# A change to a kernel

A Trainium2 kernel in raw Bass. Each change is traced through the code before it is run; then its result is given, and at the end why.

## The inputs

From the reference program:

~~~python
D_MODEL = 1024
BATCH = 1
SEQ = 1024
DEPTH = 1
D_MIX = D_MODEL
RWKV_HEAD = 64
RWKV_HEADS = 8
RWKV_WIDTH = RWKV_HEADS * RWKV_HEAD
DECAY_LORA = 64
ICLR_LORA = 64
GATE_LORA = 128
MLA_HEADS = 8
MLA_NOPE = 64
MLA_ROPE = 32
MLA_V = 64
MLA_WIDTH = MLA_HEADS * MLA_V
Q_LORA = 384
KV_LORA = 256
ROPE_BASE = 10000.0
ATTN_BLOCK = 128
D_FF = 4 * D_MODEL
ALPHA = (2 * DEPTH) ** 0.25
BETA = (8 * DEPTH) ** -0.25
LN_EPS = 1e-5
RMS_EPS = 1e-6
GN_EPS = 64e-5
RWKV_SPLITS = [RWKV_WIDTH, RWKV_WIDTH, RWKV_WIDTH, DECAY_LORA, ICLR_LORA, GATE_LORA]
MLA_SPLITS = [Q_LORA, KV_LORA, MLA_ROPE]
RWKV_COLS = sum(RWKV_SPLITS)
MLA_COLS = sum(MLA_SPLITS)
IN_COLS = RWKV_COLS + MLA_COLS
kernel_name = "hymba_rwkv7_mla_deepnorm_layer"
_drawn_inputs = setup_inputs
def setup_inputs(seed: int = 0) -> dict:
    key = jax.random.key(seed)
    ks = jax.random.split(key, 26)
    f32 = jnp.float32
    nrm = lambda k, shape, s: jax.random.normal(k, shape, f32) * s
    L = DEPTH
    x = jax.random.normal(ks[0], (BATCH, SEQ, D_MODEL), f32)
    offset = jax.random.randint(ks[1], (BATCH, 1), 0, 4096, dtype=jnp.int32)
    positions = (offset + jnp.arange(SEQ, dtype=jnp.int32)[None, :]).astype(jnp.int32)
    return {
        "x": x,
        "positions": positions,
        "w_in": nrm(ks[2], (L, D_MODEL, IN_COLS), D_MODEL ** -0.5),
        "shift_mu": jax.random.uniform(ks[3], (L, RWKV_COLS), f32),
        "decay_w0": jax.random.uniform(ks[4], (L, RWKV_WIDTH), f32, -5.0, 1.0),
        "decay_w2": nrm(ks[5], (L, DECAY_LORA, RWKV_WIDTH), 0.1),
        "iclr_a0": nrm(ks[6], (L, RWKV_WIDTH), 0.5),
        "iclr_a2": nrm(ks[7], (L, ICLR_LORA, RWKV_WIDTH), 0.1),
        "gate_g2": nrm(ks[8], (L, GATE_LORA, RWKV_WIDTH), GATE_LORA ** -0.5),
        "k_k": 0.85 + nrm(ks[9], (L, RWKV_WIDTH), 0.05),
        "k_a": 1.0 + nrm(ks[10], (L, RWKV_WIDTH), 0.05),
        "r_k": nrm(ks[11], (L, RWKV_HEADS, RWKV_HEAD), 0.1),
        "lnx_g": 1.0 + nrm(ks[12], (L, RWKV_WIDTH), 0.1),
        "lnx_b": nrm(ks[13], (L, RWKV_WIDTH), 0.01),
        "q_norm_g": 1.0 + nrm(ks[14], (L, Q_LORA), 0.1),
        "w_uq": nrm(ks[15], (L, Q_LORA, MLA_HEADS * (MLA_NOPE + MLA_ROPE)), Q_LORA ** -0.5),
        "kv_norm_g": 1.0 + nrm(ks[16], (L, KV_LORA), 0.1),
        "w_ukv": nrm(ks[17], (L, KV_LORA, MLA_HEADS * (MLA_NOPE + MLA_V)), KV_LORA ** -0.5),
        "w_out": nrm(ks[18], (L, D_MIX, D_MODEL), BETA * D_MIX ** -0.5),
        "ln1_g": 1.0 + nrm(ks[19], (L, D_MODEL), 0.1),
        "ln1_b": nrm(ks[20], (L, D_MODEL), 0.01),
        "w_ffn1": nrm(ks[21], (L, D_MODEL, D_FF), D_MODEL ** -0.5),
        "w_ffn2": nrm(ks[22], (L, D_FF, D_MODEL), BETA * D_FF ** -0.5),
        "ln2_g": 1.0 + nrm(ks[23], (L, D_MODEL), 0.1),
        "ln2_b": nrm(ks[24], (L, D_MODEL), 0.01),
    }
def setup_inputs(seed=0):
    import zlib
    import numpy as np
    out = dict(_drawn_inputs(seed))
    spreads = {}
    factors = {'decay_w2': 5.632,
     'k_k': 61.592,
     'k_a': 17.667,
     'lnx_g': 8.275,
     'lnx_b': 64.0,
     'q_norm_g': 8.0,
     'kv_norm_g': 7.917,
     'ln1_b': 5.671,
     'ln2_b': 5.711}
    for name, (base, spread) in spreads.items():
        noise = np.random.default_rng([zlib.crc32(name.encode()), seed]).standard_normal(out[name].shape)
        drawn = base * np.exp(spread * noise) if base else spread * noise
        out[name] = __import__('jax').numpy.asarray(drawn.astype(out[name].dtype))
    for name, factor in factors.items():
        out[name] = (out[name] * factor).astype(out[name].dtype)
    return out
~~~

## The kernel

This version passes the check below. Parts that the changes do not touch are left out, as marked.

~~~python
from contextlib import ExitStack
import numpy as np
import concourse.bass as bass
from concourse import mybir
ALU = mybir.AluOpType
ACT = mybir.ActivationFunctionType
F32 = mybir.dt.float32
F32R = mybir.dt.float32r
I32 = mybir.dt.int32
AX_X = mybir.AxisListType.X
P = 128
D = 1024
S = 1024
KT = D // P
TT = S // P
HALF = 512
NH = 8
HD = 64
# ... lines 19 to 25 left out
DFF = 4096
# ... lines 27 to 60 left out
    def wait(self, n=None):
# ... lines 62 to 71 left out
    def at(self, name, kb, shape, dtype=F32):
        return self.nc.alloc_sbuf_tensor_at(name, shape, dtype, offset=BASE + int(kb * KB))
def sems(nc, ctx, *names):
    return [ctx.enter_context(nc.semaphore(n)) for n in names]
def project3(nc, outs, w_hi, w_lo, r_hi, r_lo, tiles):
    for kt in range(tiles):
# ... lines 78 to 96 left out
        last = nc.tensor.matmul(out[:, c, tt, :], square[:, tt * P:(tt + 1) * P], ones_block[:, 0:P:HD],
                                start=True, stop=True)
# ... lines 99 to 104 left out
def input_projection(nc, mem, k, t, x, w_in, positions):
    x_tok = mem.at("x_tok", 38 + 48, [P, TT, D])
    x_hi = mem.at("xT_hi", 118, [P, KT, S], F32R)
    x_lo = mem.at("xT_lo", 150, [P, KT, S], F32R)
# ... lines 109 to 111 left out
    hT, cols, ident, ps = k.hT, k.cols, k.ident, k.ps
# ... lines 113 to 120 left out
    dram = lambda name, shape: nc.dram_tensor(name, shape, F32, kind="Internal").ap()
# ... lines 122 to 146 left out
    LATENTS = ((T_CQ, QLT, C_QG, QL), (T_CKV, KVLT, C_KVG, KVL))
    Z, A_, W, X = 4, 6, 6, 4
    SUM_BANK = (0, 0, 2, 2)
# ... lines 150 to 159 left out
    sums = lambda c: ps[:, SUM_BANK[c], 0:RT * TT * 2].rearrange("p (c t h) -> p c t h", c=RT, t=TT)
# ... lines 161 to 164 left out
    with ExitStack() as ctx:
# ... lines 166 to 179 left out
        normed, latents_hi, latents_lo, up_in, up_hi = sems(
# ... lines 181 to 191 left out
        def _(sp):
# ... lines 193 to 260 left out
        def _(pe):
# ... lines 262 to 353 left out
        def _(act):
# ... lines 355 to 467 left out
        def _(dve):
# ... lines 469 to 530 left out
            def normalise(n):
                step.wait()
                tile0, tiles, gain, _ = LATENTS[n]
# ... lines 534 to 587 left out
            for g in range(2):
                cut = slice(g * HALF, (g + 1) * HALF)
# ... lines 590 to 620 left out
        def _(pool):
# ... lines 622 to 639 left out
def mla(nc, mem, k, t):
    input_projection(nc, mem, k, t, *k.layer_in)
    hT, ident, ones, ps = k.hT, k.ident, k.ones, k.ps
# ... lines 643 to 680 left out
    dram = lambda name, shape: nc.dram_tensor(name, shape, F32, kind="Internal").ap()
# ... lines 682 to 686 left out
    A, O = (0, 1), (6, 7)
# ... lines 688 to 705 left out
    STAGE = {name: (n % 2, n) for n, name in enumerate(STAGED)}
    def pieces(name):
        kind, i = name
        j, _ = STAGE[name]
        rows = ROPE if kind == "rope" else HD
        first = HD if kind == "rope" else 0
        heads = range(P // rows * i, P // rows * (i + 1))
        out = []
        for src, sets_, far in ((stage_hi[j], k_hi if kind == "key" else q_hi, 0),
                                (stage_lo[j], k_lo if kind == "key" else q_lo, 1)):
            for a, h in enumerate(heads):
                if h < SETS:
                    out.append((sets_[h][first:first + rows, :], src[rows * a:rows * a + rows, :]))
            left = [a for a, h in enumerate(heads) if h >= SETS]
            if left:
                dst = {"nope": nope_d, "rope": rope_d, "key": key_d}[kind][far]
                at = rows * heads[left[0]]
                n = rows * len(left)
                out.append((dst[at:at + n, :], src[P - n:P, :]))
        return out
# ... lines 726 to 728 left out
    def nth(what, b):
        names = [name for name, _ in TAKES]
        return sum(b in banks for _, banks in TAKES[:names.index(what)])
    with ExitStack() as ctx:
# ... lines 733 to 739 left out
        made = sems(nc, ctx, "b_made0", "b_made1", "b_made2")
# ... lines 741 to 753 left out
        def _(sp):
# ... lines 755 to 849 left out
        def _(pe):
# ... lines 851 to 864 left out
            def up(banks, w, i, first, tiles):
                cut = slice(i * P, (i + 1) * P)
# ... lines 867 to 1003 left out
        def _(act):
# ... lines 1005 to 1085 left out
        def _(dve):
# ... lines 1087 to 1115 left out
            def invert(h, n):
                cut = slice(P * n, P * (n + 1))
# ... lines 1118 to 1157 left out
        def _(pool):
# ... lines 1159 to 1179 left out
            def solve_steps(js):
                for j in js:
                    shape = [P, RT, j, SB - 1 - j]
                    part = outer[:, :, 0:j * (SB - 1 - j)].rearrange("p c (a b) -> p c a b", a=j)
# ... lines 1184 to 1205 left out
        at = tt % 4 * P
        last = nc.tensor.matmul(outs[tt // 4][:, at:at + P], wide[:, tt * P:(tt + 1) * P], ident[:], start=True, stop=True)
    return last
SB = 16
# ... lines 1210 to 1213 left out
def rwkv_chunks(nc, mem, k):
    ident, ps = k.ident, k.ps
    hT, cum, kk_all, beta, mask, merge = k.hT, k.cum_all, k.kk_all, k.beta_all, k.mask, k.own_merge
    at = [118.0]
# ... lines 1218 to 1233 left out
    inv_t, inv, low_t = ([first] + new(name, tile, copies=2)
# ... lines 1235 to 1239 left out
    prod = new("product", tile)
# ... lines 1241 to 1245 left out
    FIRST, LEVELS = 4, 2
# ... lines 1247 to 1253 left out
    with ExitStack() as ctx:
# ... lines 1255 to 1266 left out
        def _(sp):
            for n in range(4):
                part = slice(n * S // 4, (n + 1) * S // 4)
# ... lines 1270 to 1284 left out
        def _(pe):
# ... lines 1286 to 1411 left out
        def _(act):
# ... lines 1413 to 1456 left out
        def _(dve):
# ... lines 1458 to 1492 left out
            def invert_sums(n):
                part = slice(P * n, P * (n + 1))
                step.mark(V.reciprocal(k.att_sum[:, part], k.att_sum[:, part]))
            def last_head_split(n):
# ... lines 1497 to 1504 left out
                else:
                    src, part = slice(64 * (n - 2), 64 * (n - 1)), slice((n - 2) * HALF, (n - 1) * HALF)
# ... lines 1507 to 1535 left out
        def _(pool):
# ... lines 1537 to 1553 left out
def mix_ffn(nc, mem, k, t, out):
    ps, x1, ident = k.ps, k.x1, k.ident
    HK = KT // 2
    NU = DFF // (2 * P)
    NP = NU // 2
    LO, HI = slice(0, HALF), slice(HALF, S)
    dram = lambda name, shape: nc.dram_tensor(name, shape, F32, kind="Internal").ap()
    HIDDEN = ("h11", "h21", "h22", "s1", "s2", "s3", "s4")
    hid_d = {n: dram(f"hid_{n}", [P, NU, HALF]) for n in HIDDEN}
# ... lines 1563 to 1574 left out
    x_hi, x_lo = k.x1T_hi, k.x1T_lo
# ... lines 1576 to 1586 left out
    t_hi = {n: mem.at(f"t{n}_hi", 126 + 16 * (n - 2), [P, HK, HALF], F32R) for n in (2, 3, 4)}
    t_lo = {n: mem.at(f"t{n}_lo", 134 + 16 * (n - 2), [P, HK, HALF], F32R) for n in (2, 3, 4)}
    MOVING = {
# ... lines 1590 to 1597 left out
    STILL = {"p1": "a11", "p2": "a12", "p3": "s4", "p4": "a22", "p5": "s1", "p6": "s2", "p7": "s3"}
# ... lines 1599 to 1603 left out
    def quarters(kb, i, first=0):
        return landed[kb][:, i, first * HK:, :].rearrange("p (c k) m -> p c (k m)", k=HK)
# ... lines 1606 to 1610 left out
    def pieces(tag, *spec):
        made, where = [], {}
        for i, (names, raw, hi, lo) in enumerate(spec):
            shape = [P, len(names), HALF]
            if raw is None:
                raw = mem.at(f"w{tag}_{i}_raw", lo, shape)[:]
            made.append((raw, mem.at(f"w{tag}_{i}_hi", hi, shape, F32R), mem.at(f"w{tag}_{i}_lo", lo, shape, F32R)))
            where.update({n: (i, j) for j, n in enumerate(names)})
# ... lines 1619 to 1626 stand in the diff
                     (S12_, None, 46, 54), (S34_, None, 50, 58))
    third_set = pieces("2", (A12_, third[:, 0:2, :, :].rearrange("p c k m -> p c (k m)"), 190, 194),
                       (("a22",), third_a22[:].rearrange("p (c k) m -> p c (k m)", c=1), 182, 184),
                       (S12_, None, 198, 202), (S34_, None, 174, 178))
    wset = lambda u: (first_set, second_set, third_set)[u] if u < 3 else (even_set, odd_set)[u % 2]
    def raw_of(u, name):
        made, where = wset(u)
        i, j = where[name]
        return made[i][0][:, j, :]
    p1_sb = mem.at("p1_sb", 186, [P, HALF])
    u3_sb = mem.at("u3_sb", 66, [P, HALF])
    u2_sb = mem.at("u2_sb", 68, [P, HALF])
# ... lines 1639 to 1655 stand in the diff
    for r, (a, b, c, d) in enumerate(STAGE):
        pair = lambda name, kb, dt=F32: mem.at(f"stage{r}_{name}", kb, [P, 2, HALF], dt)
        stage.append({"a_raw": pair("a_raw", a), "a_lo": pair("a_lo", a, F32R), "a_hi": pair("a_hi", b, F32R),
                      "b_raw": pair("b_raw", c), "b_lo": pair("b_lo", c, F32R), "b_hi": pair("b_hi", d, F32R)})
# ... lines 1660 to 1664 left out
    u3_all = [mem.at(f"u3_all{h}", kb, [P, 2, HALF]) for h, kb in enumerate((90, 186))]
# ... lines 1666 to 1680 left out
    PAIR_BANK = ((6, 0), (2, 4))
    banks = lambda b, n: ps[:, b:b + n, :]
    with ExitStack() as ctx:
        x_in, rows_in, init, w_whi, w_split, mix_mm, mixed, var_done, sd_done, scaled, normed, last_normed = sems(
# ... lines 1685 to 1687 left out
        xlo_ready, xraw_done, xlow_hi, xlow_lo, x1_out = sems(
            nc, ctx, "f_xlow_ready", "f_xlow_raw", "f_xlow_hi", "f_xlow_lo", "f_x1_out")
        b12_ready, b22_ready, b12_hi, b12_lo, b22_hi, b22_lo, t1_made, t2_made, t3_made, t4_made, first_mm, relu0 = sems(
            nc, ctx, "f_b12_ready", "f_b22_ready", "f_b12_hi", "f_b12_lo", "f_b22_hi", "f_b22_lo", "f_t1_made",
            "f_t2_made", "f_t3_made", "f_t4_made", "f_first_mm", "f_relu0")
        t_split = {n: sems(nc, ctx, f"f_t{n}_hi", f"f_t{n}_lo") for n in (1, 2, 3, 4)}
        w1_in, hi_w, lo_w, sums_w, prod, copied, sums_c, hid_done, sums_h = sems(
            nc, ctx, "f_w1_in", "f_hi_w", "f_lo_w", "f_sums_w", "f_prod", "f_copied", "f_sums_c",
            "f_hid_done", "f_sums_h")
        spilled = {n: sems(nc, ctx, f"f_spilled_{n}")[0] for n in HIDDEN}
        stage_in = sems(nc, ctx, *(f"g_stage_in{r}" for r in range(RING)))
        slot_in, x_back, rows2_in, combined, hi2, lo2, step_mm, out_mm, copied2, read2, based, added2 = sems(
# ... lines 1700 to 1703 left out
            nc, ctx, "e_init", "e_dot_in", "e_dot_mm", "e_bonus", "e_sq", "e_var_mm", "e_root", "e_scaled", "e_wide",
            "e_spread", "e_gate_mm", "e_done")
# ... lines 1706 to 1712 stand in the diff
            xt = t["x"].rearrange("o (t p) d -> p (o t) d", p=P)
            sp.wait_ge(dot_in, RT)
            sp.dma_start(x1[:, 0:4, :], xt[:, 0:4, :]).then_inc(x_in, 16)
            for i in range(AHEAD, KT):
# ... lines 1717 to 1724 left out
            def load1(u):
                if u == 2:
                    sp.dma_start(third[:, 0:2, :, :].rearrange("p c k m -> p (c k) m"), t["w_ffn1"][u]).then_inc(w1_in, 16)
                    sp.dma_start(third[:, 2, :, :], t["w_ffn1"][u + NU][:, 0:HK, :]).then_inc(w1_in, 16)
                    sp.dma_start(third_a22[:], t["w_ffn1"][u + NU][:, HK:KT, :]).then_inc(w1_in, 16)
                    return
                for i in range(2):
                    sp.dma_start(landing(u)[:, i, :, :], t["w_ffn1"][u + NU * i]).then_inc(w1_in, 16)
# ... lines 1733 to 1739 stand in the diff
                r = q % RING
                if q >= RING:
                    sp.wait_ge(step_mm, q - RING + 1)
                sp.wait_ge(spilled[A_OF[i]], 16 * (2 * p + 2))
                sp.dma_start(stage[r]["a_raw"][:], hid_d[A_OF[i]][:, 2 * p:2 * p + 2, :]).then_inc(stage_in[r], 16)
                rows, cols = B_OF[i]
                src = t["w_ffn2"][rows * NP + p][:, :, (LO, HI)[cols]]
                dst = slot[:, p, :, :] if i == 0 and p >= 2 else stage[r]["b_raw"][:]
                sp.dma_start(dst, src).then_inc(stage_in[r], 16)
            sp.wait_ge(w_split, KT)
            load1(0)
            for tt in range(4):
                sp.wait_ge(normed, tt + 1)
                sp.dma_start(x1_d[:, tt, :], x1[:, tt, :]).then_inc(x1_out, 16)
            sp.wait_ge(xlo_ready, KT)
            sp.wait_ge(x1_out, 64)
            sp.wait_ge(lo_w, 1)
            load1(1)
            for tt in range(4, TT):
                if tt < TT - 1:
                    sp.wait_ge(normed, tt + 1)
# ... lines 1761 to 1784 stand in the diff
                    load2(2)
                spill(u - 1, *SUMS)
                spill(u, ("h22", hid_done, 1), ("h11", hid_done, 3))
                if u == NU - 1:
                    sp.wait_ge(prod, prods(u, "p2"))
# ... lines 1790 to 1796 stand in the diff
                        sp.wait_ge(spilled[n], 16 * NU)
                load2(q)
                if q == 5:
                    for p in range(2):
                        sp.dma_start(slot[:, p, :, :], t["w_ffn2"][p][:, :, LO]).then_inc(slot_in, 16)
# ... lines 1802 to 1804 left out
                if q == 20:
                    sp.wait_ge(hid_done, 4 * NU)
# ... lines 1807 to 1812 left out
            for h in range(2):
                sp.wait_ge(ready2, TT + h)
                sp.dma_start(out[0, tt * P:(tt + 1) * P, (LO, HI)[h]], xo[:, tt, (LO, HI)[h]]).then_inc(stored, 16)
            sp.wait_ge(stored, 16 * (TT + 1))
        @block.tensor
        def _(pe):
            def products(tt, kts):
                tok, bank = slice(tt * P, (tt + 1) * P), mix_bank(tt)
# ... lines 1821 to 1867 left out
            def turn_low(kts):
                for kt in kts:
# ... lines 1870 to 1872 left out
            def turn_high(kt):
                if kt >= 2:
                    pe.wait_ge(b12_hi, kt - 1)
# ... lines 1876 to 1888 stand in the diff
                i, j = where[STILL[name]]
                _, a_hi, a_lo = made[i]
                b_hi, b_lo = MOVING[name]
                cut = slice(kt * P, (kt + 1) * P)
                for n, (a, b) in enumerate(((a_hi, b_hi), (a_hi, b_lo), (a_lo, b_hi))):
                    last = nc.tensor.matmul(ps[:, bank_of(u, name), :], a[:, j, cut], b(kt), start=kt == 0 and n == 0,
                                            stop=kt == HK - 1 and n == 2)
                return last
            def whole(u, name):
                i, _ = wset(u)[1][STILL[name]]
                pe.wait_ge(lo_w, split_base(u) + i + 1)
                for kt in range(HK):
                    last = one(u, name, kt)
                last.then_inc(prod, 1)
# ... lines 1903 to 1938 left out
            products(2, W_ORDER[4:]).then_inc(mix_mm, 1)
            gate(1, 2)
            spreading(1, 2)
            pe.wait_ge(mixed, 2)
# ... lines 1943 to 1945 left out
            products(3, W_ORDER[4:]).then_inc(mix_mm, 1)
            pe.wait_ge(gn_done, 2 * RT)
            pe.wait_ge(yr_lo_done, 2 * RT)
            for tt in range(4, TT - 1):
                if tt == TT - 2:
                    pe.wait_ge(mixed, 5)
                products(tt, W_ORDER).then_inc(mix_mm, 1)
            pe.wait_ge(mixed, 6)
            pe.wait_ge(normed, 4)
            turn_low(range(4))
            products(TT - 1, W_ORDER[:4])
            turn_low(range(4, KT))
# ... lines 1958 to 2004 stand in the diff
                i, p = divmod(q, NP)
                s = stage[q % RING]
                bank = PAIR_BANK[i % 2][tt // 2] + tt % 2
                tok = slice(tt * P, (tt + 1) * P)
                for n, (a, b) in enumerate((("a_hi", "b_hi"), ("a_hi", "b_lo"), ("a_lo", "b_hi"))):
                    last = nc.tensor.matmul(ps[:, bank, :], s[a][:, j, tok], s[b][:, j, :],
# ... lines 2011 to 2017 stand in the diff
                if p == 0:
                    pe.wait_ge(*BEFORE[i])
# ... lines 2020 to 2032 left out
        def _(act):
            A = nc.scalar.activation
            COPY = ACT.Copy
            def w_high(u, i):
                raw, hi, _ = wset(u)[0][i]
                A(hi[:], raw, COPY).then_inc(hi_w, 1)
# ... lines 2039 to 2096 left out
            act.wait_ge(w1_in, 32)
            w_high(0, 0)
            w_high(0, 1)
            for tt in range(2, TT - 1):
                root(tt)
            for kt in range(KT):
                act.wait_ge(xlo_ready, kt + 1)
                A(xt_raw[:, kt, :], ps[:, kt % 4, :], COPY).then_inc(xraw_done, 1)
                A(x_hi[:, kt, LO], ps[:, kt % 4, :], COPY).then_inc(xlow_hi, 1)
# ... lines 2106 to 2111 stand in the diff
                A(t_hi[4][:, kt, :], ps[:, b12_bank(kt), :], COPY).then_inc(b12_hi, 1)
                act.wait_ge(b22_ready, kt + 1)
                A(x_hi[:, HK + kt, HI], ps[:, b22_bank(kt), :], COPY).then_inc(b22_hi, 1)
            def high_t(n, kt):
                made = {1: t1_made, 2: t2_made, 3: t3_made, 4: t4_made}[n]
                src = {1: b12_raw[:, kt, :], 2: xt_raw[:, kt, :], 3: t3_raw[:, kt, :], 4: xt_raw[:, HK + kt, :]}[n]
                dst = x_hi[:, kt, HI] if n == 1 else t_hi[n][:, kt, :]
                act.wait_ge(made, kt + 1)
# ... lines 2120 to 2148 stand in the diff
                act.wait_ge(stage_in[q % RING], 32 * (q // RING + 1))
                A(s["a_hi"][:], s["a_raw"][:], COPY).then_inc(hi2, 1)
                if i in COMBINED:
# ... lines 2152 to 2174 stand in the diff
                        high2(q)
            def root2(tt):
                act.wait_ge(var2, LAST_TILES.index(tt) + 1)
                A(sd2[:, tt:tt + 1], mean_var2[:, tt, 1:2], ACT.Sqrt, bias=eps[:]).then_inc(root2_done, 1)
            def keep(i):
                dst = (p1_all, p5_all)[i]
                act.wait_ge(step_mm, NP * (i + 1))
                for h in range(2):
                    A(dst[:, 2 * h:2 * h + 2, :], banks(PAIR_BANK[i][h], 2), COPY).then_inc(copied2, 1)
# ... lines 2184 to 2194 left out
        def _(dve):
# ... lines 2196 to 2198 left out
            def w_low(u, i):
                raw, hi, lo = wset(u)[0][i]
                dve.wait_ge(hi_w, split_base(u) + i + 1)
                V.tensor_tensor(lo[:], raw, hi[:].bitcast(F32), ALU.subtract).then_inc(lo_w, 1)
# ... lines 2203 to 2262 left out
            def mix_in(tt):
                dve.wait_ge(x_in, 16 if tt < 4 else 32)
                dve.wait_ge(mix_mm, tt + 1)
                bank = mix_bank(tt)
# ... lines 2267 to 2284 left out
            for tt in range(2, TT):
                if tt == TT - 1:
                    for kt in range(KT):
                        dve.wait_ge(xraw_done, kt + 1)
                        dve.wait_ge(xlow_hi, kt + 1)
                        V.tensor_tensor(x_lo[:, kt, LO], xt_raw[:, kt, :], x_hi[:, kt, LO].bitcast(F32), ALU.subtract)\
                            .then_inc(xlow_lo, 1)
# ... lines 2292 to 2296 left out
                if tt == 3:
                    w_low(0, 0)
                    w_low(0, 1)
            last, tt = x1[:, TT - 1, :], slice(TT - 1, TT)
            dve.wait_ge(sd_done, TT)
            step.mark(V.reciprocal(sd1[:, tt], sd1[:, tt]))
            dve.wait_ge(rows_in, 32)
            step.mark(V.scalar_tensor_tensor(last, last, mean_var1[:, TT - 1, 0:1], gain1[:], ALU.subtract, ALU.mult))
# ... lines 2305 to 2310 stand in the diff
                    .then_inc(b12_lo, 1)
                dve.wait_ge(b22_hi, kt + 1)
                V.tensor_tensor(x_lo[:, HK + kt, HI], ps[:, b22_bank(kt), :], x_hi[:, HK + kt, HI].bitcast(F32), ALU.subtract)\
                    .then_inc(b22_lo, 1)
                V.tensor_tensor(t3_raw[:, kt, :], ps[:, b22_bank(kt), :], b12_raw[:, kt, :], ALU.subtract).then_inc(t3_made, 1)
            def low_t(n, kt):
                src = {1: b12_raw[:, kt, :], 2: xt_raw[:, kt, :], 3: t3_raw[:, kt, :], 4: xt_raw[:, HK + kt, :]}[n]
                hi, lo = (x_hi[:, kt, HI], x_lo[:, kt, HI]) if n == 1 else (t_hi[n][:, kt, :], t_lo[n][:, kt, :])
                dve.wait_ge(t_split[n][0], kt + 1)
                if n == 3:
                    dve.wait_ge(t2_made, kt + 1)
# ... lines 2322 to 2341 stand in the diff
                dve.wait_ge(hi2, 2 * q + h + 1)
                if h == 0:
                    V.tensor_tensor(s["a_lo"][:], s["a_raw"][:], s["a_hi"][:].bitcast(F32), ALU.subtract).then_inc(lo2, 1)
# ... lines 2345 to 2370 stand in the diff
                settle(u, 1)
                added(u, "p7", u3_sb[:], u2_sb[:])
                if nxt < NU:
                    w_low(nxt, 3)
                settle(u, 2)
                dve.wait_ge(sums_h, 4 * u)
                dve.wait_ge(spilled["h22"], 16 * u)
                added(u, "p5", hid["h22"][:], u3_sb[:])
                added(u, "p5", hid["h12"][:], u2_sb[:])
# ... lines 2380 to 2388 left out
                dve.wait_ge(spilled["h11"], 16 * u)
# ... lines 2390 to 2399 left out
            def read(i):
                dve.wait_ge(step_mm, NP * (i + 1))
                bank = PAIR_BANK[i % 2]
# ... lines 2403 to 2421 left out
            def base(n):
                dve.wait_ge(read2, 4)
                for h in range(2):
                    if n < 2:
                        at, part = xo[:, 4 + 2 * h:6 + 2 * h, (HI, LO)[n]], u3_all[h][:]
                    else:
                        at, part = xo[:, 2 * h:2 * h + 2, LO], p1_all[:, 2 * h:2 * h + 2, :]
# ... lines 2429 to 2444 left out
            for q in range(2, STEPS):
# ... lines 2446 to 2451 left out
                if q in STATS_AT:
                    tt = LAST_TILES[STATS_AT.index(q)]
                    dve.wait_ge(added2, 2)
                    dve.wait_ge(read2, 6)
# ... lines 2456 to 2463 left out
            for tt in range(4):
# ... lines 2465 to 2469 left out
                finish(tt, (slice(0, D),) if tt < 3 else (LO, HI))
        @block.gpsimd
        def _(pool):
            G = nc.gpsimd
            step = k.pool_steps.on(pool)
            def sums(u):
# ... lines 2476 to 2493 stand in the diff
                pool.wait_ge(scaled, tt + 1)
# ... lines 2495 to 2502 stand in the diff
                pool.wait_ge(t3_made, kt + 1)
                pool.wait_ge(b12_lo, kt + 1)
                G.tensor_tensor(b12_raw[:, kt, :], b12_raw[:, kt, :], b11, ALU.subtract).then_inc(t1_made, 1)
                pool.wait_ge(t1_made, kt + 1)
                G.tensor_tensor(b11, t3_raw[:, kt, :], b11, ALU.add).then_inc(t2_made, 1)
            for kt in range(HK):
# ... lines 2509 to 2527 stand in the diff
                s, at = stage[q % RING]["b_raw"][:], slot[:, p, :, :]
                pool.wait_ge(stage_in[q % RING], 32 * (q // RING + 1))
# ... lines 2530 to 2537 left out
            def add(i):
                first, kept, ready = {3: (4, (p5_all,), (based, 0)), 5: (0, (u2_all, p5_all), (read2, 6))}[i]
                for h in range(2):
                    pool.wait_ge(ready[0], ready[1] + h + 1)
                    at = xo[:, first + 2 * h:first + 2 * h + 2, HI]
                    for part in kept:
                        if part is p5_all and len(kept) > 1:
                            pool.wait_ge(added2, 3 + 2 * h)
                        G.tensor_tensor(at, at, part[:, 2 * h:2 * h + 2, :], ALU.add).then_inc(added2, 1)
# ... lines 2547 to 2554 left out
    mem = Memory(nc)
# ... lines 2556 to 2591 left out
        k.ps = ctx.enter_context(nc.psum_tensor("banks", [P, 8, HALF], F32))
# ... lines 2593 to 2605 left out
    last = np.concatenate([np.zeros((D, HD), np.float32), pe, pe[:, swap]], axis=1)
# ... lines 2607 to 2650 left out
~~~

## The check

Each version is built for the chip and then run in the instruction-level simulator with its race detector on. The run must end, and the outputs must be finite and agree with the reference within bounds. A version can fail by a data race, a semaphore race, a deadlock, NaN or inf, wrong values, a read of memory that it has not written, or a refusal by the build. The simulator fills memory that was never written with NaN and refuses most reads of bytes that still belong to an earlier tile.

## Change 1, to the kernel above

~~~diff
--- before.py
+++ after.py
@@ -1619,8 +1619,7 @@
         return made, where
     A12_, S12_, S34_ = ("a11", "a12"), ("s1", "s2"), ("s3", "s4")
     first_set = pieces("0", (A12_, quarters(190, 0), 198, 190), (("a21", "a22"), quarters(190, 1), 202, 194))
-    second_set = pieces("1", (A12_, quarters(46, 0), 42, 38), (("s2", "s4"), quarters(46, 0), 54, 46),
-                        (("s3", "a22"), quarters(46, 1), 58, 50), (("s1",), None, 62, 188))
+    second_set = pieces("1", (A12_, quarters(46, 0), 42, 46), (("a21", "a22"), quarters(46, 1), 38, 50))
     even_set = pieces("e", (A12_, quarters(70, 0), 190, 194), (("a22",), quarters(70, 1, 1), 182, 184),
                       (S12_, None, 198, 202), (S34_, None, 174, 178))
     odd_set = pieces("o", (A12_, quarters(70, 0), 42, 38), (("a22",), quarters(70, 1, 1), 62, 64),
@@ -1639,17 +1638,22 @@
     hid = {n: mem.at(f"tile_{n}", 78 + 2 * i, [P, HALF])
            for i, n in enumerate(("h11", "h12", "h21", "h22", "s1", "s2", "s3", "s4"))}
     ORDER = ("p1", "p5", "p6", "p7", "p3", "p2", "p4")
-    order = lambda u: ("p1", "p2", "p3", "p7", "p5", "p6", "p4") if u == 1 else ORDER
+    PLAIN = 2
     BANKS = (4, 5, 6, 7, 0, 1, 2, 3)
     READ = {"p1": 1, "p6": 1, "p7": 2, "p5": 4, "p3": 5, "p2": 6, "p4": 7}
-    FIRST = ("h11", "h21", "h12", "h22")
-    nth = lambda u, name: 7 * (u - 1) + order(u).index(name)
+    nth = lambda u, name: 7 * (u - PLAIN) + ORDER.index(name)
     bank_of = lambda u, name: BANKS[nth(u, name) % 8]
     b12_bank = lambda kt: 4 + 2 * (kt % 2)
     b22_bank = lambda kt: 5 + 2 * (kt % 2)
-    first_relu = [mem.at(f"first_relu{i}", kb, [P, HALF]) for i, kb in enumerate((174, 176, 70, 72))]
+    RELU = {(u, f"h{i + 1}{h + 1}"): 4 * h + 2 * u + i for u in range(PLAIN) for h in range(2) for i in range(2)}
+    first_relu = [mem.at(f"first_relu{i}", kb, [P, HALF]) for i, kb in enumerate((54, 56, 58, 60, 62, 188, 54, 56))]
+    S_NAMES = ("s1", "s2", "s3", "s4")
+    def hidden(u, name):
+        if u < PLAIN and name[0] == "h":
+            return first_relu[RELU[u, name]]
+        return hid[("h11", "h12", "h21", "h22")[S_NAMES.index(name)]] if u == 0 else hid[name]
     landed_by = lambda u: 32 * (u + 1) + (16 if u >= 2 else 0)
-    split_base = lambda u: 0 if u == 0 else 4 * u - 2
+    split_base = lambda u: 2 * u if u < 2 else 4 * u - 4
     RING = 6
     STAGE = ((190, 194, 198, 202), (174, 178, 182, 70), (6, 10, 14, 18), (22, 26, 30, 34), (38, 42, 46, 50), (74, 78, 82, 86))
     stage = []
@@ -1706,7 +1710,7 @@
         yr_hi_done, yr_lo_done = sems(nc, ctx, "e_yr_hi", "e_yr_lo")
         block = ctx.enter_context(nc.Block())
         half = (LO, HI)
-        prods = lambda u, name: 7 * (u - 1) + order(u).index(name) + 1
+        prods = lambda u, name: nth(u, name) + 1
         T_ALL = HK
         @block.sync
         def _(sp):
@@ -1733,7 +1737,7 @@
             def spill(u, *which):
                 for name, done, count in which:
                     sp.wait_ge(done, 4 * u + count)
-                    sp.dma_start(hid_d[name][:, u, :], hid[name][:]).then_inc(spilled[name], 16)
+                    sp.dma_start(hid_d[name][:, u, :], hidden(u, name)[:]).then_inc(spilled[name], 16)
             SUMS = (("s1", sums_h, 1), ("s3", sums_h, 2), ("s2", sums_h, 3), ("s4", sums_h, 4))
             def load2(q):
                 i, p = divmod(q, NP)
@@ -1761,24 +1765,28 @@
                 else:
                     sp.wait_ge(last_normed, 1)
                 sp.dma_start(x1_d[:, tt, :], x1[:, tt, :]).then_inc(x1_out, 16)
-            sp.wait_ge(sums_w, 4)
             sp.wait_ge(b12_ready, HK)
             sp.wait_ge(b22_ready, HK)
             sp.wait_ge(x1_out, 16 * TT)
             load1(2)
-            spill(0, ("h22", hid_done, 1), ("h11", hid_done, 3), ("h21", hid_done, 4))
-            for u in range(1, NU):
+            for done in t_split[1]:
+                sp.wait_ge(done, T_ALL)
+            sp.wait_ge(sums_w, 1)
+            sp.wait_ge(hi_w, split_base(2) + 1)
+            load1(3)
+            HIDS = (("h22", hid_done, 1), ("h11", hid_done, 3), ("h21", hid_done, 4))
+            spill(0, *HIDS)
+            spill(0, *SUMS)
+            spill(1, *HIDS)
+            for u in range(PLAIN, NU):
                 if u < NU - 2:
-                    if u == 1:
-                        sp.wait_ge(hid_done, 4)
-                        sp.wait_ge(t_split[1][1], T_ALL)
                     sp.wait_ge(lo_w, split_base(u + 1) + 2)
-                    sp.wait_ge(sums_w, 4 * (u + 1))
+                    sp.wait_ge(sums_w, 4 * u)
                     load1(u + 2)
                 if u == NU - 1:
-                    sp.wait_ge(prod, 7 * (NU - 2))
+                    sp.wait_ge(prod, 7 * (NU - 1 - PLAIN))
                     sp.wait_ge(lo_w, split_base(NU))
-                    sp.wait_ge(sums_w, 4 * (NU - 1))
+                    sp.wait_ge(sums_w, 4 * (NU - PLAIN))
                     load2(0)
                     load2(1)
                     sp.wait_ge(prod, prods(u, "p5"))
@@ -1790,7 +1798,7 @@
                     load2(3)
                 spill(u, ("h21", hid_done, 4))
             spill(NU - 1, *SUMS)
-            sp.wait_ge(prod, 7 * (NU - 1))
+            sp.wait_ge(prod, 7 * (NU - PLAIN))
             for q in range(4, STEPS):
                 if q == 5:
                     for n in HIDDEN:
@@ -1876,13 +1884,18 @@
                     pe.wait_ge(t3_made, kt - 1)
                 turn(b12_bank(kt), 4, kt).then_inc(b12_ready, 1)
                 turn(b22_bank(kt), 4, HK + kt).then_inc(b22_ready, 1)
-            def first(i, kt, b_hi, b_lo, bank):
-                made, _ = first_set
-                _, a_hi, a_lo = made[i]
-                j, cut = kt // HK, slice(kt % HK * P, (kt % HK + 1) * P)
-                for n, (a, b) in enumerate(((a_hi, b_hi), (a_hi, b_lo), (a_lo, b_hi))):
-                    last = nc.tensor.matmul(ps[:, bank, :], a[:, j, cut], b, start=kt == 0 and n == 0,
-                                            stop=kt == KT - 1 and n == 2)
+            def plain(u, i, cut, kts):
+                if cut == LO:
+                    right = lambda kt: (x_hi[:, kt, LO], x_lo[:, kt, LO])
+                else:
+                    right = lambda kt: (t_hi[4][:, kt, :], t_lo[4][:, kt, :]) if kt < HK else (x_hi[:, kt, HI], x_lo[:, kt, HI])
+                _, a_hi, a_lo = (first_set, second_set)[u][0][i]
+                for kt in kts:
+                    b_hi, b_lo = right(kt)
+                    j, at = kt // HK, slice(kt % HK * P, (kt % HK + 1) * P)
+                    for n, (a, b) in enumerate(((a_hi, b_hi), (a_hi, b_lo), (a_lo, b_hi))):
+                        last = nc.tensor.matmul(ps[:, 2 * u + i, :], a[:, j, at], b, start=kt == 0 and n == 0,
+                                                stop=kt == KT - 1 and n == 2)
                 return last
             def one(u, name, kt):
                 made, where = wset(u)
@@ -1958,47 +1971,39 @@
             products(TT - 1, W_ORDER[4:]).then_inc(mix_mm, 1)
             pe.wait_ge(lo_w, 2)
             pe.wait_ge(xlow_hi, HK + 2)
-            for part in range(2):
-                pe.wait_ge(xlow_lo, HK * (part + 1))
+            pe.wait_ge(xlow_lo, HK)
+            for i in range(2):
+                plain(0, i, LO, range(HK))
+            pe.wait_ge(mixed, TT)
+            pe.wait_ge(normed, TT - 1)
+            pe.wait_ge(last_normed, 1)
+            turn_high(0)
+            turn_high(1)
+            pe.wait_ge(xlow_lo, KT)
+            for i in range(2):
+                plain(0, i, LO, range(HK, KT)).then_inc(first_mm, 1)
+            for i in range(2):
+                turn_high(2 + i)
+                pe.wait_ge(lo_w, 3 + i)
+                plain(1, i, LO, range(KT)).then_inc(first_mm, 1)
+            pe.wait_ge(b12_lo, HK)
+            pe.wait_ge(b22_lo, HK)
+            for u in range(PLAIN):
                 for i in range(2):
-                    for kt in range(HK * part, HK * (part + 1)):
-                        last = first(i, kt, x_hi[:, kt, LO], x_lo[:, kt, LO], i)
-                    if part:
-                        last.then_inc(first_mm, 1)
-                if not part:
-                    pe.wait_ge(mixed, TT)
-                    pe.wait_ge(normed, TT - 1)
-                    pe.wait_ge(last_normed, 1)
-                    for kt in range(2):
-                        turn_high(kt)
-            for kt in range(HK):
-                pe.wait_ge(b12_lo, kt + 1)
-                pe.wait_ge(b22_lo, kt + 1)
-                for i in range(2):
-                    for n, part in enumerate((kt, HK + kt)):
-                        b_hi, b_lo = (t_hi[4][:, kt, :], t_lo[4][:, kt, :]) if n == 0 else (x_hi[:, part, HI], x_lo[:, part, HI])
-                        made, _ = first_set
-                        _, a_hi, a_lo = made[i]
-                        cut = slice(kt * P, (kt + 1) * P)
-                        for m, (a, b) in enumerate(((a_hi, b_hi), (a_hi, b_lo), (a_lo, b_hi))):
-                            last = nc.tensor.matmul(ps[:, 2 + i, :], a[:, n, cut], b, start=kt == 0 and n == 0 and m == 0,
-                                                    stop=kt == HK - 1 and n == 1 and m == 2)
-                    if kt == HK - 1:
-                        last.then_inc(first_mm, 1)
-                if kt + 2 < HK:
-                    turn_high(kt + 2)
+                    pe.wait_ge(relu0, 2 * u + i + 1)
+                    plain(u, i, HI, range(KT)).then_inc(first_mm, 1)
             BUILT = {"p7": t_split[3][1], "p5": t_split[1][1], "p6": t_split[2][1], "p4": t_split[4][1]}
-            for u in range(1, NU):
-                for name in order(u):
+            for u in range(PLAIN, NU):
+                for name in ORDER:
                     n = nth(u, name)
                     if n == 0:
                         pe.wait_ge(t3_made, HK)
                     elif 4 <= n < 8:
-                        pe.wait_ge(relu0, n - 3)
+                        pe.wait_ge(relu0, n + 1)
                     elif n >= 8:
                         before, j = divmod(n - 8, 7)
-                        pe.wait_ge(sums_c, 7 * before + READ[order(before + 1)[j]])
-                    if u == 1 and name in BUILT:
+                        pe.wait_ge(sums_c, 7 * before + READ[ORDER[j]])
+                    if u == PLAIN and name in BUILT:
                         pe.wait_ge(BUILT[name], T_ALL)
                     whole(u, name)
             def pair(q, j, tt):
@@ -2011,7 +2016,7 @@
                                             start=p == 0 and j == 0 and n == 0,
                                             stop=p == NP - 1 and j == 1 and n == 2)
                 return last
-            BEFORE = ((sums_c, 7 * (NU - 2) + 4), (sums_c, 7 * (NU - 1)), (copied2, 2), (copied2, 4), (read2, 2), (read2, 4),
+            BEFORE = ((sums_c, 7 * (NU - 1 - PLAIN) + 4), (sums_c, 7 * (NU - PLAIN)), (copied2, 2), (copied2, 4), (read2, 2), (read2, 4),
                       (read2, 6))
             for q in range(LAST):
                 i, p = divmod(q, NP)
@@ -2106,6 +2111,7 @@
             root(TT - 1)
             act.wait_ge(w1_in, 64)
             w_high(1, 0)
+            w_high(1, 1)
             def second_half(kt):
                 act.wait_ge(b12_ready, kt + 1)
                 A(b12_raw[:, kt, :], ps[:, b12_bank(kt), :], COPY)
@@ -2120,29 +2126,34 @@
                 A(dst, src, COPY).then_inc(t_split[n][0], 1)
             def first_part(i):
                 act.wait_ge(first_mm, i + 1)
-                if i >= 2:
-                    act.wait_ge(t_split[1][1], T_ALL)
-                A(first_relu[i][:], ps[:, i, :], ACT.Relu).then_inc(relu0, 1)
-            second_half(0)
-            second_half(1)
+                if i >= 6:
+                    act.wait_ge(sums_h, 4)
+                    act.wait_ge(spilled[("h11", "h21")[i - 6]], 16)
+                A(first_relu[i][:], ps[:, i % 4, :], ACT.Relu).then_inc(relu0, 1)
+            for kt in range(HK):
+                second_half(kt)
+            act.wait_ge(x1_out, 16 * TT)
             first_part(0)
             first_part(1)
-            second_half(2)
-            second_half(3)
             for kt in range(HK):
                 high_t(3, kt)
-            act.wait_ge(x1_out, 16 * TT)
-            act.wait_ge(sums_w, 4)
-            for i in (1, 2, 3):
-                w_high(1, i)
+            first_part(2)
+            first_part(3)
             for kt in range(HK):
                 high_t(1, kt)
                 high_t(2, kt)
-            act.wait_ge(first_mm, 4)
+            first_part(4)
+            first_part(5)
+            act.wait_ge(w1_in, landed_by(2))
+            w_high(2, 0)
+            w_high(2, 1)
+            act.wait_ge(sums_w, 4)
+            w_high(2, 2)
+            w_high(2, 3)
+            first_part(6)
+            first_part(7)
             for kt in range(HK):
                 high_t(4, kt)
-            first_part(2)
-            first_part(3)
             def high2(q):
                 i, p = divmod(q, NP)
                 s = stage[q % RING]
@@ -2152,23 +2163,21 @@
                     act.wait_ge(combined, COMBINED.index(i) * NP + p + 1)
                 src = slot[:, p, :, :] if i in (1, 2) or (i == 0 and p >= 2) else s["b_raw"][:]
                 A(s["b_hi"][:], src, COPY).then_inc(hi2, 1)
-            for u in range(1, NU):
+            for u in range(PLAIN, NU):
                 nxt = u + 1
                 if nxt < NU:
                     act.wait_ge(w1_in, landed_by(nxt))
-                    if nxt > 2:
-                        act.wait_ge(prod, 7 * (nxt - 2))
+                    if nxt > 3:
+                        act.wait_ge(prod, 7 * (nxt - 3))
                     w_high(nxt, 0)
-                if u > 1:
-                    act.wait_ge(sums_c, 7 * (u - 2) + 6)
+                if u > PLAIN:
+                    act.wait_ge(sums_c, 7 * (u - 3) + 6)
                 act.wait_ge(prod, prods(u, "p1"))
                 A(p1_sb[:], ps[:, bank_of(u, "p1"), :], COPY).then_inc(copied, 1)
                 if nxt < NU:
                     w_high(nxt, 1)
-                    act.wait_ge(sums_w, 4 * nxt)
+                    act.wait_ge(sums_w, 4 * (nxt - 1))
                     w_high(nxt, 2)
-                    if nxt == 2:
-                        act.wait_ge(hid_done, 4)
                     w_high(nxt, 3)
                 else:
                     for q in range(4):
@@ -2305,6 +2314,7 @@
             step.wait()
             V.scalar_tensor_tensor(last, last, sd1[:, tt], bias1[:], ALU.mult, ALU.add).then_inc(last_normed, 1)
             w_low(1, 0)
+            w_low(1, 1)
             def second_half(kt):
                 dve.wait_ge(b12_hi, kt + 1)
                 V.tensor_tensor(t_lo[4][:, kt, :], b12_raw[:, kt, :], t_hi[4][:, kt, :].bitcast(F32), ALU.subtract)\
@@ -2322,20 +2332,27 @@
                 V.tensor_tensor(lo, src, hi.bitcast(F32), ALU.subtract).then_inc(t_split[n][1], 1)
             for kt in range(HK):
                 second_half(kt)
-            for i in (1, 2, 3):
-                w_low(1, i)
-            dve.wait_ge(first_mm, 4)
-            for n in (3, 1, 2, 4):
+            for n in (3, 1, 2):
                 for kt in range(HK):
                     low_t(n, kt)
-            w_low(2, 0)
+            def first_squares(u):
+                for name in ("h22", "h12", "h11", "h21"):
+                    i = RELU[u, name]
+                    dve.wait_ge(relu0, i + 1)
+                    V.tensor_tensor(first_relu[i][:], first_relu[i][:], first_relu[i][:], ALU.mult).then_inc(hid_done, 1)
+            first_squares(0)
+            for i in range(4):
+                w_low(2, i)
+            first_squares(1)
+            for kt in range(HK):
+                low_t(4, kt)
             def squared(name):
                 V.scalar_tensor_tensor(hid[name][:], hid[name][:], 0.0, hid[name][:], ALU.max, ALU.mult).then_inc(hid_done, 1)
             def added(u, name, dst, part):
                 dve.wait_ge(prod, prods(u, name))
                 V.tensor_tensor(dst, ps[:, bank_of(u, name), :], part, ALU.add).then_inc(sums_c, 1)
             def settle(u, n):
-                dve.wait_ge(sums_c, 7 * (u - 1) + n)
+                dve.wait_ge(sums_c, 7 * (u - PLAIN) + n)
             def low2(q, h):
                 i, p = divmod(q, NP)
                 s = stage[q % RING]
@@ -2345,26 +2362,17 @@
                     return
                 src = slot[:, p, :, :] if i in (1, 2) or (i == 0 and p >= 2) else s["b_raw"][:]
                 V.tensor_tensor(s["b_lo"][:], src, s["b_hi"][:].bitcast(F32), ALU.subtract).then_inc(lo2, 1)
-            dve.wait_ge(t_split[4][1], T_ALL)
-            dve.wait_ge(t_split[4][0], T_ALL)
-            for name in ("h22", "h12", "h11", "h21"):
-                i = FIRST.index(name)
-                dve.wait_ge(relu0, i + 1)
-                V.tensor_tensor(hid[name][:], first_relu[i][:], first_relu[i][:], ALU.mult).then_inc(hid_done, 1)
-            dve.wait_ge(x1_out, 16 * TT)
-            for u in range(1, NU):
+            for u in range(PLAIN, NU):
                 nxt = u + 1
                 if nxt < NU:
-                    if u > 1:
-                        w_low(nxt, 0)
-                    else:
-                        dve.wait_ge(sums_w, 5)
+                    w_low(nxt, 0)
                     w_low(nxt, 1)
-                if u == 1:
-                    dve.wait_ge(sums_w, 8)
-                    dve.wait_ge(hid_done, 4)
+                if u == PLAIN:
+                    dve.wait_ge(sums_w, 4)
+                    for name in S_NAMES:
+                        dve.wait_ge(spilled[name], 16)
                 settle(u, 0)
-                dve.wait_ge(copied, u)
+                dve.wait_ge(copied, u - 1)
                 added(u, "p6", u2_sb[:], p1_sb[:])
                 if nxt < NU:
                     w_low(nxt, 2)
@@ -2476,18 +2484,20 @@
                 a11, a12, a21, a22 = (block_of(u, n) for n in ("a11", "a12", "a21", "a22"))
                 s1, s2, s3, s4 = (raw_of(u, n) for n in ("s1", "s2", "s3", "s4"))
                 if u == 2:
-                    pool.wait_ge(first_mm, 4)
-                elif u > 2:
-                    pool.wait_ge(prod, 7 * (u - 2))
+                    pool.wait_ge(first_mm, 6)
+                elif u == 3:
+                    pool.wait_ge(first_mm, 8)
+                    for name in ("h11", "h21", "h22"):
+                        pool.wait_ge(spilled[name], 32)
+                else:
+                    pool.wait_ge(prod, 7 * (u - 3))
                 pool.wait_ge(w1_in, landed_by(u))
                 G.tensor_tensor(s1, a21, a22, ALU.add).then_inc(sums_w, 1)
-                pool.wait_ge(sums_w, 4 * (u - 1) + 1)
+                pool.wait_ge(sums_w, 4 * (u - 2) + 1)
                 G.tensor_tensor(s3, a11, a21, ALU.subtract).then_inc(sums_w, 1)
-                if u == 1:
-                    pool.wait_ge(lo_w, 3)
-                pool.wait_ge(sums_w, 4 * (u - 1) + 2)
+                pool.wait_ge(sums_w, 4 * (u - 2) + 2)
                 G.tensor_tensor(s2, s1, a11, ALU.subtract).then_inc(sums_w, 1)
-                pool.wait_ge(sums_w, 4 * (u - 1) + 3)
+                pool.wait_ge(sums_w, 4 * (u - 2) + 3)
                 G.tensor_tensor(s4, a12, s2, ALU.subtract).then_inc(sums_w, 1)
             pool.wait_ge(rows_in, 32)
             for tt in range(TT - 1):
@@ -2495,8 +2505,6 @@
                 step.mark(G.tensor_tensor(x1[:, tt, :], x1[:, tt, :], gain1[:], ALU.mult))
                 step.wait()
                 G.tensor_tensor(x1[:, tt, :], x1[:, tt, :], bias1[:], ALU.add).then_inc(normed, 1)
-            pool.wait_ge(mix_mm, TT)
-            sums(1)
             pool.wait_ge(xlow_lo, KT)
             for kt in range(HK):
                 b11 = xt_raw[:, kt, :]
@@ -2509,19 +2517,28 @@
                 pool.wait_ge(t2_made, kt + 1)
                 G.tensor_tensor(xt_raw[:, HK + kt, :], xt_raw[:, HK + kt, :], xt_raw[:, kt, :], ALU.subtract).then_inc(t4_made, 1)
             def hidden_sums(u):
-                h11, h12, h21, h22, s1, s2, s3, s4 = (hid[n][:] for n in ("h11", "h12", "h21", "h22", "s1", "s2", "s3", "s4"))
+                h11, h12, h21, h22, s1, s2, s3, s4 = (hidden(u, n)[:] for n in ("h11", "h12", "h21", "h22") + S_NAMES)
+                if u == 0:
+                    pool.wait_ge(t4_made, HK)
+                if u < PLAIN:
+                    for done in t_split[(2, 4)[u]]:
+                        pool.wait_ge(done, T_ALL)
                 for name, ready, a, b, dst, op in (("s1", 2, h12, h22, s1, ALU.add), ("s3", 3, h11, h12, s3, ALU.subtract),
                                                    ("s2", 3, s1, h11, s2, ALU.subtract), ("s4", 4, h21, s2, s4, ALU.subtract)):
                     pool.wait_ge(hid_done, 4 * u + ready)
-                    if u:
+                    if u >= PLAIN:
                         pool.wait_ge(spilled[name], 16 * u)
                     if name in ("s2", "s4"):
                         pool.wait_ge(sums_h, 4 * u + (2 if name == "s2" else 3))
                     G.tensor_tensor(dst, a, b, op).then_inc(sums_h, 1)
-            for u in range(1, NU):
+            sums(2)
+            hidden_sums(0)
+            hidden_sums(1)
+            for u in range(PLAIN, NU):
                 if u < NU - 1:
                     sums(u + 1)
-                hidden_sums(u - 1)
+                if u > PLAIN:
+                    hidden_sums(u - 1)
             hidden_sums(NU - 1)
             def combine(q):
                 i, p = divmod(q, NP)
~~~

### Trace

1. The diff in order.
 - `second_set` shrinks to two entries: raw and lo at 46 and 50, hi at 42 and 38.
 - `PLAIN = 2`; `nth`, `prods` and `split_base` are re-based; `first_relu` becomes eight 2 KiB names at 54, 56, 58, 60, 62, 188, 54, 56. `hidden(u, name)` sends unit 0's sums to `hid["h11"..."h22"]`.
 - SP: `load1(3)` moves up, then spills of units 0 and 1, then the loop from u=2.
 - PE: `plain` computes units 0 and 1 in banks 0 to 3; the main loop starts at 2.
 - ACT and DVE: eight relus, `first_squares`, `high_t(4)` and `low_t(4)` late, splits of unit 2 early.
 - Pool: `sums(1)` goes; `sums(2)`, `hidden_sums(0)` and `hidden_sums(1)` precede the loop.

2. Split counts. `split_base` gives 0, 2, 4, 8 for u=0..3. Units 0 and 1 split two entries each, units 2 and 3 four each. `pe.wait_ge(lo_w, 3 + i)` therefore names `w_low(1, i)`. The counts agree.

3. PSUM banks 0 to 3. `first_mm` counts run: unit 0 LO 1, 2; unit 1 LO 3, 4; unit 0 HI 5, 6; unit 1 HI 7, 8. `first_part(i)` waits i+1 and reads bank i%4: i=0 bank 0, i=4 bank 0 again, i=7 bank 3. PE waits `relu0, 2 * u + i + 1` before restarting bank 2u+i. Could `plain(1, ...)` hit a bank still read by the low turns? `xlow_lo >= KT` comes first, and DVE signals it only after `xlow_hi`. In the main loop n=4..7 takes banks 0..3 and waits `relu0` 5..8. Closed. The zero-region rule is kept, since the interleaved turns go to banks 4 to 7.

4. `t_hi[4]` holds B12 until the HI passes finish. `high_t(4)` follows `first_part(7)`, which waits `first_mm` 8; `low_t(4)` waits `t_split[4][0]`. The overwrite is ordered.

5. SBUF reuse for unit 2. hi at 190 and 198, lo at 194 and 202 cover `first_set`. ACT reaches `w_high(2, 0)` after `first_part(5)`, hence `first_mm` 6, when unit 0 is finished. Pool's `sums(2)` waits `first_mm` 6. DVE has passed `relu0` 6. The location of `third` is on an omitted line; the old unit 1 occupied 54 to 64 and 188 while `third` could already be landed, so the new relus there do not add an overlap with it.

6. Relus 6 and 7 reuse 54 and 56. ACT waits `sums_h` 4 and `spilled["h11"]` or `["h21"]` at 16. Can those waits be filled by unit 1's spills? `spill(1, h11)` waits `hid_done` 7, and `first_squares(1)` begins with h22, which waits `relu0` 8. So `first_part(6)` and `(7)` have passed before those DMAs issue. For h11 and h21 each 16 belongs to unit 0 alone.

7. Unit 3 reuse. h12 of unit 1 at 54, once squared, is read only by Pool's s1 and s3 steps, whose completion is waited before s4. `w_high(3, 1)` writes 62, where unit 0's h12 was; `sums_h` 4 was waited. Closed.

8. Deadlock. SP stops at `hi_w` 5 and `sums_w` 1; ACT gets there with relus 0 to 5 that need no spill, and Pool's `sums(2)` needs `first_mm` 6 and `w1_in` 112, already loaded. Then `spill(0, *HIDS)` frees relu 6. `hidden_sums(0)` needs `t_split[2]`, done before the first squares. `hidden_sums(1)` needs `t_split[4]`, whose ACT part follows relu 7. No cycle appears. Those two waits before `load1(3)` also ensure that the `w1_in` 112 waits are passed before more increments start.

9. Same question for the sums. DVE at u=2:
 `for name in S_NAMES: dve.wait_ge(spilled[name], 16)`
 It protects unit 0's sums, which sit in `hid["h11"]` and its neighbours, before `added(2, ...)` rewrites them. The 16 must come from `spill(0, *SUMS)`. The next increment of `spilled["s1"]` is SP's `spill(u - 1, *SUMS)` at u=2, that is `spill(1, s1)`.
 What orders that DMA after the first one landed, or after DVE's wait? SP's conditions are `lo_w >= 10`, `sums_w >= 8` and `sums_h >= 5`.
 - `lo_w` 10 is `w_low(3, 1)`, which DVE issues before the wait in question.
 - `sums_w` 8 needs `sums(3)`, which waits spills of h11, h21, h22 at 32, not of s1..s4.
 - `sums_h` 5 comes from `hidden_sums(1)`, where `if u >= PLAIN` skips the `spilled` wait.
 None of the three is a wait on `spilled["s1"]` itself, or contains passage of DVE's wait.

10. Does queue order supply it? `spill(0, s1)` is issued before `spill(1, h21)` on the same SP queue, and the latter's completion is waited. The Trainium skill (DMA: Bandwidth & Descriptors) says that completion is not FIFO per issuing engine, and that when two DMAs in flight share one semaphore a count can pass before the earlier one has fully landed. If that applies here, increments from unit 0's and unit 1's s1 spills could both be outstanding, and a wait for 16 could be met by a mixture.

11. Earlier users of these semaphores compared. Before the change, `hidden_sums(u)` waited `spilled[name]` at 16u before producing the next sums, so each spill issued only after the previous one was complete. Separate buffers for units 0 and 1 removed that chain. For h22 the waits on it are 32, the sum of both, so that count is unambiguous. The Pool wait of 32 on the sums is unambiguous for the same reason. The wait of 16 on s1..s4, made four times, is not the sum of both.

12. Consequence. The wait stands before DVE's rewrites of `hid["h22"]` and `hid["h11"]`, where unit 0's sums sit. On a usual schedule the first DMAs have long landed and values come out right. If several increments can meet this wait, a detector of such waits would have its case here, ahead of any data conflict.

13. Weighing. Banks, split counts, relu reuse and progress close. The remaining fault is the `spilled[s]` wait at 16, if `spill(1, *SUMS)` is unordered against the increments that it counts. The forecast is a semaphore race. The main doubt is whether the detector treats DMAs issued on one queue as completing in order.

Verdict before the run: it fails with a semaphore race (chance of passing: 27 in 100).

### Result

The version failed with a data race.

~~~text
RaceCondition: Single-core race (core 0)
WRITE(w2_1_lo_8133) without proper synchronization with prior op READ(w_third_a22_8101) which is Pool instruction #122, but this WRITE is only synchronized with Pool instructions through #117.
Prior Instruction I-14253 :  PL TensorTensor wait:S[f_w1_in]>=112 out=[dt.float32@w2_2_raw_8134_set:[[1024, 128], [1, 512]]] in=[dt.float32@w_third_8100_set+1024:[[1536, 128], [1, 512]], dt.float32@w_third_a22_8101_set:[[512, 128], [1, 512]]] op=AluOpType.add  update:S[f_sums_w]++1
Current Instruction I-13274 : DVE TensorTensor wait:S[f_hi_w]>=6 out=[dt.float32r@w2_1_lo_8133_set:[[512, 128], [1, 512]]] in=[dt.float32@w_third_a22_8101_set:[[512, 128], [1, 512]], dt.float32@w2_1_hi_8132_set:[[512, 128], [1, 512]]] op=AluOpType.subtract  update:S[f_lo_w]++1
~~~

## Trying a fix

DVE instruction I-13274 is `w_low(2, 1)`: it waits `hi_w` 6 and writes `w2_1_lo`, laid over `third_a22`. Pool #122, I-14253, is the `s1` step of `sums(2)` and still reads that tile; DVE is ordered with Pool only through #117. ACT's `w_high(2, 1)`, which gives `hi_w` 6, comes before its wait for `sums_w` 4. The old DVE waited `sums_w` 5, unit 2's first sum, before this split. The change moved the splits into `for i in range(4)` and dropped that wait. With `sums(1)` gone the count is 1, wanted on DVE before i=1; `w_high(2, 2)` already orders splits 2 and 3. Steps 9 to 11 doubted the order of the second increments of `spilled["s1"]` to `["s4"]`; the patch lets SP see 16 on each before `spill(1, *SUMS)`.

~~~diff
--- before.py
+++ after.py
@@ -1779,4 +1779,6 @@
             spill(0, *SUMS)
             spill(1, *HIDS)
+            for name in S_NAMES:
+                sp.wait_ge(spilled[name], 16)
             for u in range(PLAIN, NU):
                 if u < NU - 2:
@@ -2343,4 +2345,6 @@
             first_squares(0)
             for i in range(4):
+                if i == 1:
+                    dve.wait_ge(sums_w, 1)
                 w_low(2, i)
             first_squares(1)
~~~

`sums_w` 1 marks the only read of `third_a22` by Pool as finished, and it needs `first_mm` 6, which DVE has passed with `relu0` 6, so no cycle appears. The SP waits name DMAs already issued and put every later increment after the 16 that DVE counts. No space changes. The main risk is another overlap hidden by the first, as the places of `third` and the landings stand on omitted lines. Chance of passing: 66 in 100.

The patched version passed the check.

The run confirms the repair of the `third_a22` race; the patched version was not run on a chip. The `sums_w` 1 wait cures it, giving up only the overlap of `w_low(2, 1)` with Pool's first sum. The address of `third_a22` was inferred from the message. No run shows a need for the SP waits.

## Why change 1 failed

The rule that decides is that an in-place write must be ordered after another engine's read of the same bytes. The Trainium skill (architecture page) says that engines run in parallel and only semaphores order them, so a chip could compute s1 from the lo part; this was not run on a chip. Before change 1, `dve.wait_ge(sums_w, 5)` protected the read: four sums of unit 1 plus unit 2's s1.

The trace in hindsight. Step 5 stopped short. It checked unit 2's split buffers only against unit 0's matmuls, left out a22's 182 and 184 and the S34 pair 174 and 178, and never asked whether Pool's read of a22 precedes DVE's lo write. The diff showed the clue: the deleted `dve.wait_ge(sums_w, 5)` stood directly before `w_low(nxt, 1)`, and its count is exactly unit 2's first sum. Step 1 listed no removed wait.

Steps 9 to 13 forecast a semaphore race on `spilled[name]` at 16 for s1 to s4. The first run reported a data race instead. The patched version adds SP waits at that place together with the DVE wait, so its pass does not show that the forecast race existed. Step 13's "The remaining fault is the `spilled[s]` wait at 16" is false: the split of a22 was open, which no step had examined.

To carry over. When a rewrite moves the splitting of weights earlier and deletes a wait beside it, count what the deleted wait stood for. Check that every other engine's read of the raw buffer is ordered before an in-place lo write.
